# A change to a kernel

A Trainium2 kernel in raw Bass. Each change is traced through the code before it is run; then its result is given, and at the end why.

## The inputs

From the reference program:

~~~python
D_MODEL = 1024
BATCH = 1
SEQ = 512
DEPTH = 1
D_MIX = D_MODEL
D_HG = D_MIX // 2
HG_HEAD_DIM = 128
HG_HEADS = D_HG // HG_HEAD_DIM
D_RG = D_MIX - D_HG
RG_BLOCKS = 8
RG_BLOCK_DIM = D_RG // RG_BLOCKS
RG_CONV_W = 4
RG_CONV_LEFT = RG_CONV_W // 2
RG_C = 8.0
D_FF = 2816
CHUNK = 64
EPS = 1e-6
N_MOD = 9
IN_COLS = 5 * D_HG + 2 * D_RG
kernel_name = "hymba_hgrn2_rglru_macaron_adaln"
~~~

The reference program's inputs, by name, type and shape:

~~~text
x: float32 [1, 512, 1024]
c: float32 [1, 1024]
w_ada: float32 [1, 1024, 9216]
b_ada: float32 [1, 9216]
ffn1_norm: float32 [1, 1024]
ffn1_w1: float32 [1, 1024, 2816]
ffn1_w3: float32 [1, 1024, 2816]
ffn1_w2: float32 [1, 2816, 1024]
mix_norm: float32 [1, 1024]
w_in: float32 [1, 1024, 3584]
hg_lb_fwd: float32 [2, 512]
hg_lb_bwd: float32 [2, 512]
hg_out_norm: float32 [1, 128]
rg_conv_w: float32 [1, 4, 512]
rg_conv_b: float32 [1, 512]
rg_wa_fwd: float32 [1, 8, 64, 64]
rg_ba_fwd: float32 [1, 512]
rg_wx_fwd: float32 [1, 8, 64, 64]
rg_bx_fwd: float32 [1, 512]
rg_lam_fwd: float32 [1, 512]
rg_wa_bwd: float32 [1, 8, 64, 64]
rg_ba_bwd: float32 [1, 512]
rg_wx_bwd: float32 [1, 8, 64, 64]
rg_bx_bwd: float32 [1, 512]
rg_lam_bwd: float32 [1, 512]
w_out: float32 [1, 1024, 1024]
ffn2_norm: float32 [1, 1024]
ffn2_w1: float32 [1, 1024, 2816]
ffn2_w3: float32 [1, 1024, 2816]
ffn2_w2: float32 [1, 2816, 1024]
final_norm: float32 [1024]
~~~

## The kernel

This version passes the check below. Parts that the changes do not touch are left out, as marked.

~~~python
from contextlib import ExitStack
from itertools import islice
import numpy as np
import concourse.bass as bass
from concourse import mybir
F32 = mybir.dt.float32
F32R = mybir.dt.float32r
U8 = mybir.dt.uint8
ALU = mybir.AluOpType
ACT = mybir.ActivationFunctionType
P = 128
HALF = P // 2
T = 512
HT = T // 2
D = 1024
FF = 2816
KD = D // P
KF = FF // P
TC = T // P
HEADS = 4
RT = 4
N_MOD = 9
EPS = 1e-6
UNIT = KD * P
# ... lines 25 to 30 left out
PLAIN = 4
U_FFN1 = 0
U_DOWN1 = U_FFN1 + 2 * PLAIN
U_MIX = U_DOWN1 + KF
N_Z = 28
U_OUT = U_MIX + N_Z
# ... lines 37 to 40 left out
PAIRS = (KF - PLAIN) // 2
# ... lines 42 to 57 left out
DOWN_ROWS, MIX_ROWS = 40, 8
# ... lines 59 to 67 left out
def build(nc, xt, wu, ws, wada, c_rows, vecs_in, bd_in, consts_in, out):
    with ExitStack() as ctx:
        place = [nc.sbuf_base + (-nc.sbuf_base) % 64]
        def at(name, shape, dt, offset):
            n = int(np.prod(shape[1:])) * (1 if dt == U8 else 4)
            return nc.alloc_sbuf_tensor_at(name, shape, dt, offset=offset), offset + (n + 63) // 64 * 64
        def sb(name, shape, dt=F32):
            t, place[0] = at(name, shape, dt, place[0])
            return t
        def on_line(offset, phase):
            return offset + (phase - offset) % LINES
        def sem(name):
            return ctx.enter_context(nc.semaphore(name))
        x = sb("x", [P, KD, T])
        h_at = place[0]
        hhi = sb("hhi", [P, KD, T], F32R)
        hlo = sb("hlo", [P, KD, T], F32R)
# ... lines 85 to 92 left out
        whi, wlo = whiw[0][:, :, 0:UNIT], wlow[0][:, :, 0:UNIT]
        hi4, lo4 = (w[0][:, :, 0:UNIT].rearrange("p u (q n) -> p u q n", q=2) for w in (hi4w, lo4w))
        vecs = sb("vecs", [P, N_VEC])
        ident = sb("ident", [P, P])
        ones = sb("ones", [P, P])
        epst = sb("epst", [P, 1])
        cs32 = sb("cs32", [P, KD, COLUMNS])
        mods = sb("mods", [P, N_MOD * KD])
        scale = sb("scale", [P, 3 * KD])
        gates = sb("gates", [P, 3 * KD])
        rms = sb("rms", [P, TC])
        rinv = sb("rinv", [P, TC])
        tmp = sb("tmp", [P, 2, T])
        small = sb("small", [P, 136])
        sp4, nsp4 = small[:, 0:8], small[:, 8:16]
        lbm, omh = small[:, 16:24], small[:, 24:32]
# ... lines 109 to 114 stand in the diff
        raw2, off = at("raw2", [P, 2, UNIT], F32, off)
        rows, _ = at("rows", [P, 2, T], F32, off)
        sq, _ = at("sq", [P, 4, T], F32, arena + 2 * KF * T * 4)
        outt, _ = at("outt", [P, KD, T], F32, h_at)
        off = arena
        ghi2, _ = at("ghi2", [P, KF, T], F32R, off)
        forms, off = at("forms", [P, 4, 2, KD // 2 * HT], F32R, off + PLAIN * T * 4)
        xs, off = at("xs", [P, 2, T], F32, off)
        sraw_a0, off = at("sraw_a0", [P, 4, T], F32, off)
# ... lines 124 to 129 stand in the diff
        lox, off = at("lox", [P, 3, T], F32R, on_line(off, PHASE + 192))
        sraw_a = (sraw_a0, raw[:].rearrange("p u (q n) -> p (u q) n", q=2))
        sraw_b = (sraw_b0, sraw_b1)
        g2_at = on_line(off, PHASE)
        g2, off = at("g2", [P, KF, T], F32, g2_at)
        glo2, _ = at("glo2", [P, KF, T], F32R, g2_at)
        h32, t_at = at("h32", [P, KD, T], F32, g2_at + PLAIN * T * 4)
# ... lines 137 to 143 left out
        p1c, off = at("p1c", [P, 2, HT], F32, c_at)
        u2, off = at("u2", [P, HT], F32, off)
        u34, off = at("u34", [P, 2, HT], F32, off)
# ... lines 147 to 152 stand in the diff
        vn, off = at("vn", [P, TC, T], F32, off)
        pt, off = at("pt", [P, TC * TC, P], F32, off)
        w3, off = at("w3", [P, 2, 3, T], F32, off)
# ... lines 156 to 161 left out
        tot, off = at("tot", [P, 2, TC], F32, off)
        etot, off = at("etot", [P, 2, 2, TC], F32, off)
        lgend, off = at("lgend", [P, TC], F32, off)
        masks, _ = at("masks", [P, 5, 32], U8, off)
        fine, _ = at("fine", [P, TC, 32], F32, off + 192)
# ... lines 167 to 182 left out
        psum = ctx.enter_context(nc.psum_tensor("psum", [P, 8, T], F32))
        bank = [psum[:, b, :] for b in range(8)]
        def modq(q):
            return bank[6][:, 4 + 4 * q:8 + 4 * q]
# ... lines 187 to 195 stand in the diff
            return sq if n == 2 else sq2
        def half_sums(n, hf):
            return bank[6 + hf][:, 0:2]
        def half_rb(n, hf):
            return bank[6 + hf][:, 0:HT]
        def half_out(n, d, hf):
# ... lines 202 to 209 stand in the diff
            return X_AT[n] + d + 1 + 2 * hf
        def scaled(n, d):
            if n == 2 and d % 3 == 2:
                return csum[:, 0:T]
# ... lines 214 to 227 left out
        hi_done, lo_done, unit_used = sem("hi_done"), sem("lo_done"), sem("unit_used")
        ones_set, cs_done, small_done = sem("ones_set"), sem("cs_done"), sem("small_done")
        ada_added, mod_ready = sem("ada_added"), sem("mod_ready")
        cols_ready = sem("cols_ready")
        c_loaded, csr_loaded, csr_done = sem("c_loaded"), sem("csr_loaded"), sem("csr_done")
        sq_done, sq_added, sq_used = sem("sq_done"), sem("sq_added"), sem("sq_used")
# ... lines 234 to 237 left out
        silu_done, gate_prod, ghi_done, glo_done = sem("silu_done"), sem("gate_prod"), sem("ghi_done"), sem("glo_done")
        half_done, x_part = sem("half_done"), sem("x_part")
# ... lines 240 to 244 left out
        g2hi_done, g2lo_done = sem("g2hi_done"), sem("g2lo_done")
        h32_done, t32_done, fhi_done, flo_done = sem("h32_done"), sem("t32_done"), sem("fhi_done"), sem("flo_done")
        x_ready, out_ready, stored = sem("x_ready"), sem("out_ready"), sem("stored")
# ... lines 248 to 253 stand in the diff
        rg_step, rg_scanned = sem("rg_step"), sem("rg_scanned")
        clamped, k_done, ln_done = sem("clamped"), sem("k_done"), sem("ln_done")
        cum_step, cum_ready, tot_ready, etot_done = sem("cum_step"), sem("cum_ready"), sem("tot_ready"), sem("etot_done")
# ... lines 257 to 265 left out
        def mod(name, i=0, n=1):
            m = MODS.index(name) * KD + i
            return mods[:, m:m + n]
        SHIFT = ("sh1", "sh2", "sh3")
        STEPS = 4 + len(LEVELS)
        COARSE = (3, 4)
        W = 32
# ... lines 273 to 321 left out
        def _(sp_):
# ... lines 323 to 339 left out
            def unit_pair(j):
                for s in range(2):
                    sp_.wait_ge(lo_done, 2 * j + (s - 1))
# ... lines 343 to 352 left out
            for n in range(2):
# ... lines 354 to 356 left out
                if n == 0:
                    sp_.wait_ge(lo_done, 5)
# ... lines 359 to 361 left out
                sp_.wait_ge(lo_done, u_down)
# ... lines 363 to 372 left out
                for d in range(KD):
                    sp_.wait_ge(out_ready, KD * hf + d + 1)
                    sp_.dma_start(out[d * P:(d + 1) * P, cols(hf)], outt[:, d, cols(hf)]).then_inc(stored, 16)
# ... lines 376 to 381 stand in the diff
                    pool.wait_ge(sq_done, SQUARES_AT[n] + 4)
                    nc.gpsimd.tensor_tensor(sq[:, 0:2, :], sq[:, 0:2, :], sq[:, 2:4, :], ALU.add).then_inc(sq_added, 1)
                    pool.wait_ge(sq_added, ADDED_AT[n] + 1)
                    nc.gpsimd.tensor_tensor(sq[:, 0, :], sq[:, 0, :], sq[:, 1, :], ALU.add).then_inc(sq_added, 1)
# ... lines 386 to 395 stand in the diff
                               ).then_inc(sum_loaded[s], 16)
            def long_sums(j, s):
                if not (opens(j) and s == 0):
                    pool.wait_ge(slo_done, 8 * j + (4 * s - 1))
                pool.wait_ge(sum_loaded[s], 16 * j + 16)
                nc.gpsimd.tensor_tensor(xs[:, 0, :], sraw_a[s][:, 2, :], sraw_a[s][:, 0, :], ALU.add).then_inc(xs_done, 1)
                pool.wait_ge(third_loaded[s], 16 * j + 16)
                pool.wait_ge(xs_done, 4 * j + (2 * s + 1))
                nc.gpsimd.tensor_tensor(xs[:, 1, :], xs[:, 0, :], sraw_b[s][:], ALU.add).then_inc(xs_done, 1)
# ... lines 405 to 417 stand in the diff
                    pool.wait_ge(ada_added, r - 3)
                pool.dma_start(ada[r % 4][:], wada[16 + r]).then_inc(ada_loaded[r % 4], 16)
            def down_rows(n):
                pool.wait_ge(slo_done, 4 * GROUPS * (n + 1))
                pool.dma_start(csr[:], c_rows).then_inc(csr_loaded, 16)
                first, behind = (0, DOWN_ROWS) if n == 0 else (DOWN_ROWS + MIX_ROWS, 8 * (N_MOD - 2))
                for r in range(first, behind):
# ... lines 425 to 427 left out
                    if r == 28:
                        add_squares(1, 0)
            up_sums(0)
            down_rows(0)
            add_squares(1, 1)
            pool.wait_ge(unit_used, U_MIX)
            pool.wait_ge(sq_used, USED_AT[2])
# ... lines 435 to 443 left out
            for r in range(DOWN_ROWS, DOWN_ROWS + MIX_ROWS):
                load_row(r)
            for ct in range(RT):
# ... lines 447 to 454 stand in the diff
            add_squares(3, 1)
        @block.scalar
        def _(act):
            def hi(j, slot):
                act.wait_ge(raw_loaded[slot], 16 if isinstance(j, int) and j == 0 else 16 * j)
                if not (isinstance(j, int) and j == 0):
                    act.wait_ge(unit_used, 2 * j + (slot - 1))
                nc.scalar.activation(whi[:, slot, :], raw[:, slot, :], ACT.Copy).then_inc(hi_done, 1)
            def hi_u(u):
                if u < N_UNITS:
# ... lines 465 to 472 stand in the diff
            def root_half(n, hf):
                act.wait_ge(sq_used, USED_AT[n] + 3 + hf)
# ... lines 475 to 481 stand in the diff
                nc.scalar.activation(sq0[:, d, :], x[:, d, :], ACT.Square).then_inc(sq_done, 1)
            def hi_extra(slot):
                act.wait_ge(extra_loaded[slot], 16)
                nc.scalar.activation(whi2[:, slot, :], raw2[:, slot, :], ACT.Copy).then_inc(hi_done, 1)
            def h_copy(n, d):
                nc.scalar.activation(h32[:, d, :], scaled(n, d), ACT.Identity, bias=mod(SHIFT[n], d)).then_inc(h32_done, 1)
            def first_h(d):
                act.wait_ge(block_ready, 2 * (d // 2) + 1)
                act.wait_ge(htmp_done, d + 1)
                nc.scalar.activation(hhi[:, d, :], tmp[:, d % 2, :], ACT.Identity, bias=mod("sh1", d)).then_inc(hhi_done, 1)
            def rows_copy(q):
# ... lines 493 to 495 left out
                nc.scalar.activation(rows[:, q % 2, :], bank[4], ACT.Copy).then_inc(rows_copied, 1)
            def h_upper(n, d, hf=0):
                act.wait_ge(htmp_done, tile_at(n, d, hf))
                at_ = cols(hf) if n == 1 and d < 4 else slice(0, T)
                nc.scalar.activation(hhi[:, d, at_], scaled(n, d)[:, at_], ACT.Identity,
                                     bias=mod(SHIFT[n], d)).then_inc(hhi_done, 1)
            def turn(n, u):
# ... lines 503 to 512 left out
                if n == 1:
                    h_upper(n, 3, 0)
                    hi_u(u + 1)
                root_half(n, 1)
                if n == 1:
                    for d in range(KD):
                        h_upper(n, d, 1)
                        if d == 4:
                            hi_u(u + 2)
            def hi_second(slot):
                act.wait_ge(raw_loaded[slot], 32)
                act.wait_ge(unit_used, slot + 1)
                nc.scalar.activation(whi[:, slot, :], raw[:, slot, :], ACT.Copy).then_inc(hi_done, 1)
            def up_step(n, f, fp, i):
# ... lines 527 to 533 stand in the diff
                elif f:
                    hi_second(0)
                act.wait_ge(unit_used, 2 * j + 1)
                if n or f:
                    act.wait_ge(gate_prod, f + PLAIN * n)
                nc.scalar.activation(silu_of, bank[fp], ACT.Silu).then_inc(silu_done, 1)
                if is_last:
                    group_upper(PAIRS * n, 0, 0)
                    group_upper(PAIRS * n, 0, 1)
                elif not is_early:
                    hi(j + 1, 1)
                elif f:
                    hi_second(1)
                act.wait_ge(gate_prod, f + (PLAIN * n + 1))
                nc.scalar.activation(ghi2[:, f, :], g32_of, ACT.Copy).then_inc(ghi_done, 1)
            def group_upper(j, s, part):
                if opens(j) and s == 0:
                    if part < 2:
                        act.wait_ge(unit_used, DOWN_AT[j // PAIRS] - 1 + part)
                else:
                    act.wait_ge(prod_done, 14 * j + (7 * s - (5, 3, 1, 0)[part]))
                if part == 3:
                    act.wait_ge(third_loaded[s], 16 * j + 16)
                if part < 2:
                    act.wait_ge(sum_loaded[s], 16 * j + 16)
                    src, dst = sraw_a[s][:, 2 * part:2 * part + 2, :], hi4[:, part]
                elif part == 2:
                    act.wait_ge(xs_done, 4 * j + (2 * s + 2))
                    src, dst = xs[:], hix[:, 0:2, :]
                else:
                    src, dst = sraw_b[s][:], hix[:, 2, :]
                nc.scalar.activation(dst, src, ACT.Copy).then_inc(shi_done, 1)
            def first_copy(j, s):
# ... lines 567 to 569 left out
                nc.scalar.activation(p1c[:, s, :], sum_bank(0, s), ACT.Copy).then_inc(p1_copied, 1)
            def group_silu(j):
                act.wait_ge(prod_done, 14 * j + 7)
                if opens(j):
                    act.wait_ge(gate_prod, PLAIN * (j // PAIRS + 1))
                else:
                    act.wait_ge(g2_done, 2 * j)
                nc.scalar.activation(silu2[:, 0:HT], sum_bank(6, 0), ACT.Silu).then_inc(silu2_done, 1)
# ... lines 578 to 603 left out
            def ffn_up(n):
                j0 = PAIRS * n
# ... lines 606 to 683 left out
            def z_post(m):
# ... lines 685 to 692 left out
                src = z_bank(m)
# ... lines 694 to 700 left out
                else:
# ... lines 702 to 704 left out
                    slot = {"f": 0, "q": 1, "b": 2}[what]
                    nc.scalar.activation(w3[:, i % 2, slot, :], src, ACT.Tanh, scale=0.5).then_inc(z_evac, 1)
            def logs(h):
                if h:
                    act.wait_ge(cum_ready, 2 * h)
                for lane in range(2):
                    c = 4 * lane + h
                    act.wait_ge(clamped, 2 * h + lane + 1)
                    nc.scalar.activation(lg[:, 517 * lane:517 * lane + T], w3[:, h % 2, 2 * lane, :], ACT.Ln,
                                         bias=lbm[:, c:c + 1], scale=omh[:, c:c + 1]).then_inc(ln_done, 1)
                for lane in range(2):
# ... lines 716 to 718 left out
                    nc.scalar.activation(k, k, ACT.Identity, bias=omk[:, c:c + 1],
                                         scale=nomh[:, c:c + 1]).then_inc(k_done, 1)
            def gate_post(dr, ct):
# ... lines 722 to 725 left out
                nc.scalar.activation(ra[:, ct, :], bank[gate_bank(dr, ct)], ACT.Tanh, bias=half_b[:, gi:gi + 1],
                                     scale=0.5).then_inc(gate_evac, 1)
                nc.scalar.activation(ri[:, ct, :], bank[gate_bank(dr, ct) + 1], ACT.Tanh, bias=half_b[:, 8 + gi:9 + gi],
                                     scale=0.5).then_inc(gate_evac, 1)
                act.wait_ge(gate_evac, 2 * gi + 1)
                nc.scalar.activation(rt[:, ct, :], ra[:, ct, :], ACT.Tanh, bias=sp4[:, gi:gi + 1],
                                     scale=sp4[:, gi:gi + 1]).then_inc(tanh_done, 1)
# ... lines 733 to 739 left out
            def rg_exp(dr, ct):
                gi = RT * dr + ct
                act.wait_ge(tanh_done, gi + 1)
                nc.scalar.activation(ra[:, ct, :], ra[:, ct, :], ACT.Exp, bias=nsp4[:, gi:gi + 1],
                                     scale=nsp4[:, gi:gi + 1]).then_inc(a_done, 1)
# ... lines 745 to 771 left out
            def decay_far(h):
                act.wait_ge(qk_done, 10 * h + 2)
                act.wait_ge(etot_done, h + 1)
                for i, (e, lane, c, by) in enumerate(((0, 0, 3, 2), (1, 0, 0, 1), (1, 1, 0, 1), (0, 1, 3, 2))):
                    ins = nc.scalar.activation(far[:, i, :], qk[:, e, lane, c * P:(c + 1) * P], ACT.Copy,
                                               scale=etot[:, h % 2, lane, by:by + 1])
                ins.then_inc(far_done, 1)
            def block_copy(h, s):
# ... lines 780 to 782 left out
                src = score_bank(h, s)
# ... lines 784 to 787 left out
                else:
                    p4 = pt[:].rearrange("p (a b) t -> p a b t", a=TC)
                    dst = {1: p4[:, 0:2, 2:4, :], 2: p4[:, 2:4, 0:2, :], 3: pt[:, 0:16:5, :]}[s]
                    src = (src.rearrange("p (b t) -> p b t", b=4) if s == 3
# ... lines 792 to 802 left out
            def o_root(h):
                act.wait_ge(osum_done, h + 1)
                nc.scalar.activation(rms[:], sums(4), ACT.Sqrt, bias=epst[:],
                                     scale=1.0 / P).then_inc(orms_done, 1)
# ... lines 807 to 809 left out
            def y_upper(k):
# ... lines 811 to 815 left out
                src = hr[:, k, :] if k < RT else on[:, k - RT, :]
# ... lines 817 to 839 left out
            for r in range(HEADS):
# ... lines 841 to 849 left out
                for g, steps in enumerate(STEPS_AT[r == 3]):
# ... lines 851 to 891 left out
                    if r == 3:
                        if g and g % 2 == 0:
                            hi_u(U_OUT + g // 2 + 1)
                        if g == 1:
                            y_upper(2)
                            y_upper(3)
                        if g == 2:
                            y_upper(4)
# ... lines 900 to 918 stand in the diff
        def _(dve):
            def lo(j, slot):
                dve.wait_ge(hi_done, 2 * j + (slot + 1))
                nc.vector.tensor_tensor(wlo[:, slot, :], raw[:, slot, :], whi[:, slot, :],
                                        ALU.subtract).then_inc(lo_done, 1)
            def lo_u(u):
                if u < N_UNITS:
                    lo(u // 2, u % 2)
            def ada_row(r):
# ... lines 928 to 930 left out
                if k == 0 and r:
                    dve.wait_ge(mod_ready, r // 8)
                nc.vector.tensor_tensor_reduce(ada[r % 4][:], ada[r % 4][:], csr[:], 1.0, 0.0, ALU.mult, ALU.add,
                                               modt[:, k:k + 1]).then_inc(ada_added, 1)
                if k == 7:
                    j = r // 8 + 2
                    dve.wait_ge(ada_added, r + 1)
                    nc.vector.tensor_tensor(mods[:, 8 * j:8 * j + 8], modt[:],
                                            vecs[:, 8 * j + VEC["b_ada"]:8 * j + VEC["b_ada"] + 8], ALU.add).then_inc(mod_ready, 1)
            def add_first_squares(i):
                dve.wait_ge(sq_done, 4 * i + 4)
                a = 4 * i
                nc.vector.tensor_tensor(sq0[:, a:a + 2, :], sq0[:, a:a + 2, :], sq0[:, a + 2:a + 4, :], ALU.add
                                        ).then_inc(sq_added, 1)
                dve.wait_ge(sq_added, 2 * i + 1)
                nc.vector.tensor_tensor(sq0[:, a, :], sq0[:, a, :], sq0[:, a + 1, :], ALU.add).then_inc(sq_added, 1)
            def rows_add(q):
                dve.wait_ge(rows_done, 2 * q + 2)
                dve.wait_ge(rows_copied, q + 1)
                nc.vector.tensor_tensor(rows[:, q % 2, :], rows[:, q % 2, :], bank[5], ALU.add).then_inc(rows_added, 1)
# ... lines 951 to 957 left out
            def block_columns(q):
                if q == LAST:
                    dve.wait_ge(late_added, 4)
                    src = modt[:, 0:4]
                else:
                    dve.wait_ge(block_summed, q + 1)
                    src = modq(q)
# ... lines 965 to 979 left out
            def first_lower(d):
                dve.wait_ge(hhi_done, d + 1)
                nc.vector.scalar_tensor_tensor(hlo[:, d, :], tmp[:, d % 2, :], mod("sh1", d), hhi[:, d, :], ALU.add,
                                               ALU.subtract).then_inc(hlo_done, 1)
            def lower_extra(slot):
                dve.wait_ge(hi_done, 3 + slot)
                nc.vector.tensor_tensor(wlo2[:, slot, :], raw2[:, slot, :], whi2[:, slot, :], ALU.subtract
                                        ).then_inc(lo_done, 1)
# ... lines 988 to 993 left out
            def h_scaled(n, d, hf=0):
# ... lines 995 to 1000 left out
                elif n != 2 and d >= 2:
                    dve.wait_ge(hlo_done, tile_at(n, d - 2, 1 if d >= 4 else hf))
                by = scale[:, KD * n + d:KD * n + d + 1]
                if n == 2:
                    nc.vector.scalar_tensor_tensor(scaled(n, d), x[:, d, :], by, rb(n), ALU.mult, ALU.mult
                                                   ).then_inc(htmp_done, 1)
                elif d >= 4:
                    two = [t.rearrange("p (h t) -> p h t", h=2) for t in (tmp[:, d % 2, :], x[:, d, :])]
                    nc.vector.scalar_tensor_tensor(two[0], two[1], by, psum[:, 6:8, 0:HT], ALU.mult, ALU.mult
                                                   ).then_inc(htmp_done, 1)
# ... lines 1011 to 1016 stand in the diff
                nc.vector.scalar_tensor_tensor(hlo[:, d, at_], scaled(n, d)[:, at_], mod(SHIFT[n], d), hhi[:, d, at_], ALU.add,
                                               ALU.subtract).then_inc(hlo_done, 1)
            def first_turn(u):
# ... lines 1020 to 1025 left out
                lo_u(u)
# ... lines 1027 to 1034 left out
                lo_u(u + 1)
                for d in range(KD + 1):
                    if d == 6:
                        lo_u(u + 2)
                    if d < KD:
                        h_scaled(1, d, 1)
                    if d:
                        h_lower(1, d - 1, 1)
            def up_step(n, f, fp, i):
# ... lines 1044 to 1051 stand in the diff
                dve.wait_ge(silu_done, f + (PLAIN * n + 1))
                if after_first:
                    dve.wait_ge(glo_done, f + PLAIN * n)
                nc.vector.tensor_tensor(g32_of, silu_of, bank[2 + fp], ALU.mult).then_inc(gate_prod, 1)
                if is_last:
                    group_lower(PAIRS * n, 0, 1)
                elif after_first:
                    lo(j + 1, 1)
                dve.wait_ge(ghi_done, f + (PLAIN * n + 1))
                nc.vector.tensor_tensor(glo2[:, f, :], g32_of, ghi2[:, f, :], ALU.subtract).then_inc(glo_done, 1)
            def update(n, d, src):
                if n == 1:
                    dve.wait_ge(unit_used, U_OUT + max(OUT_BLOCKS.index((KD - 1, d)) // 8 + 1, 5 + (d > 1)))
                else:
                    dve.wait_ge(unit_used, DOWN_AT[n // 2] + HALF_UNITS
                                + (0 if d < 4 else PAIR_UNITS + d - 3))
                nc.vector.scalar_tensor_tensor(x[:, d, :], src, gates[:, KD * n + d:KD * n + d + 1], x[:, d, :],
                                               ALU.mult, ALU.add).then_inc(x_ready, 1)
            def update_part(n, d):
                dve.wait_ge(unit_used, DOWN_AT[n // 2] + HALF_UNITS + PAIR_UNITS)
                nc.vector.scalar_tensor_tensor(x[:, d, :], bank[d - 4], gates[:, KD * n + d:KD * n + d + 1], x[:, d, :],
                                               ALU.mult, ALU.add).then_inc(x_part, 1)
            def update_half(n, d, hf):
                if hf == 0:
                    dve.wait_ge(half_done, n + d - 5)
                else:
                    dve.wait_ge(unit_used, DOWN_AT[n // 2] + HALF_UNITS + PAIR_UNITS + d - 3)
                dve.wait_ge(x_part, n + d - 5)
                nc.vector.scalar_tensor_tensor(x[:, d, cols(hf)], half_out(n + 1, d, hf), gates[:, KD * n + d:KD * n + d + 1],
                                               x[:, d, cols(hf)], ALU.mult, ALU.add).then_inc(x_ready, 1)
            def gate_columns(n):
                dve.wait_ge(mod_ready, (1, 4, 7)[n])
                nc.vector.tensor_scalar(gates[:, KD * n:KD * n + KD], mod(("g1", "g2", "g3")[n], 0, KD), (0.5, 1.0, 0.5)[n], None,
                                        ALU.mult).then_inc(cols_ready, 1)
            def scale_columns(n):
                dve.wait_ge(mod_ready, (3, 6)[n - 1])
# ... lines 1088 to 1120 left out
            def group_lower(j, s, part):
# ... lines 1122 to 1124 left out
                if part < 2:
                    src, up, dst = sraw_a[s][:, 2 * part:2 * part + 2, :], hi4[:, part], lo4[:, part]
                elif part == 2:
                    src, up, dst = xs[:], hix[:, 0:2, :], lox[:, 0:2, :]
                else:
                    src, up, dst = sraw_b[s][:], hix[:, 2, :], lox[:, 2, :]
# ... lines 1131 to 1165 left out
            def token_sum(i, a, b):
                f, t = FORM_ORDER[i]
                dst = t32[:, t, :].rearrange("p (k t) -> p k t", t=HT)
# ... lines 1169 to 1203 left out
            def ffn_up(n):
                j0 = PAIRS * n
# ... lines 1206 to 1297 left out
            def convolve(ct):
                dve.wait_ge(z_evac, ct + 1)
                dve.wait_ge(rxp_zero, 2)
                for j in range(4):
                    tap = vec("conv_w", 4 * j + ct)
                    src = rxp[:, ct, j:j + T]
# ... lines 1304 to 1333 left out
            def z_post(m):
                what, i = Z_UNITS[m]
                lo_u(U_MIX + m + 2)
                if what in "qg":
                    dst = w3[:, i % 2, 1, :] if what == "q" else sg[:, i, :]
# ... lines 1339 to 1407 left out
            def mask_in_block(h, s):
# ... lines 1409 to 1411 left out
                src = score_bank(h, s)[:, 0:TC * W].rearrange("p (b t) -> p b t", b=TC)
# ... lines 1413 to 1435 left out
            def y_lower(k):
                dve.wait_ge(yhi_done, k + 1)
                src = hr[:, k, :] if k < RT else on[:, k - RT, :]
# ... lines 1439 to 1467 left out
            for r in range(HEADS):
# ... lines 1469 to 1543 left out
                else:
                    o_norm(2)
                    lo_u(U_OUT + 4)
            y_lower(6)
            rms_inverse(3, orms_done, orinv_done)
# ... lines 1549 to 1561 stand in the diff
                if d < KD:
# ... lines 1563 to 1568 stand in the diff
                if d == 0:
                    dve.wait_ge(rb_done, ROOTS_AT[3] + hf + 1)
                nc.vector.scalar_tensor_tensor(outt[:, d, cols(hf)], x[:, d, cols(hf)], vec("norm3", d), half_rb(3, hf),
# ... lines 1572 to 1585 left out
        def _(pe):
            def three(dst, slot, col, rhi, rlo, start, stop, up=whi, low=wlo):
                a, b = up[:, slot, col:col + P], low[:, slot, col:col + P]
                nc.tensor.matmul(dst, a, rhi, start=start, stop=False)
                nc.tensor.matmul(dst, a, rlo, start=False, stop=False)
# ... lines 1591 to 1606 stand in the diff
                for s in range(2):
                    pe.wait_ge(lo_done, 2 * j + (s + 1))
                    if not (isinstance(f, int) and f < 2) or n:
                        pe.wait_ge((silu_done, gate_prod)[s], f + (PLAIN * n - 1))
                    for k in range(KD):
                        ins = three(bank[2 * s + fp], s, k * P, hhi[:, k, :], hlo[:, k, :], k == 0, k == KD - 1)
                    ins.then_inc(unit_used, 1)
            def down_unit(n, half, slot, rhs, first, last, wait_for):
                wait_for()
                for t in range(2):
                    rhi, rlo = rhs(t)
                    for d in range(4):
                        ins = three(bank[(4, 0)[half] + d], slot, (4 * t + d) * P, rhi, rlo, first and t == 0,
                                    last and t == 1 and (half == 0 or d >= 2))
                ins.then_inc(unit_used, 1)
            def rhs_of(n, k):
                return lambda t: tuple(g[:, bass.ds(k + t, 1), :].rearrange("p a t -> p (a t)") for g in (ghi2, glo2))
            def product(j, s, i):
                first = opens(j)
                if i == 0:
                    if not first:
                        pe.wait_ge((silu2_done, g2_done)[s], 2 * j - 1)
                    elif s:
                        pe.wait_ge(gate_prod, PLAIN * (j // PAIRS + 1))
# ... lines 1631 to 1638 left out
                if i == 4 and first and s == 0:
                    pe.wait_ge(gate_prod, PLAIN * (j // PAIRS + 1))
# ... lines 1641 to 1644 left out
                dst = sum_bank(i, s)
# ... lines 1646 to 1663 left out
            def ffn_down(n):
                u0 = DOWN_AT[n]
                behind = PAIRS * (n + 1)
# ... lines 1667 to 1677 left out
                def wait_second():
                    pe.wait_ge(lo_done, u + 1)
                    pe.wait_ge(g2_done, 2 * behind)
                down_unit(n, 1, u % 2, rhs_of(n, 0), True, False, wait_second)
                with pe.Fori(0, (PAIR_UNITS - 3) // 2) as i:
                    for s in range(2):
                        v = u + 1 + s
                        def wait_in(v=v):
                            pe.wait_ge(lo_done, 2 * i + (v + 1))
                        down_unit(n, 1, v % 2, rhs_of(n, 4 * i + (2 + 2 * s)), False, False, wait_in)
                for s in range(2):
                    v = u0 + HALF_UNITS + PAIR_UNITS - 2 + s
                    def wait_pair(v=v):
                        pe.wait_ge(lo_done, v + 1)
# ... lines 1692 to 1695 left out
                def last_blocks(d, hf, ks):
                    v = unit_of(d)
                    if (d, hf) == (7, 1):
                        pe.wait_ge(x_ready, x_at(norm, 6))
# ... lines 1700 to 1703 left out
                for d in (4, 5):
                    pe.wait_ge(lo_done, unit_of(d) + 1)
                    for k in range(8):
                        rhi, rlo = rhs_of(n, KF - 8 + k)(0)
                        ins = three(bank[d - 4], unit_of(d) % 2, k * P, rhi, rlo, False, k == 7)
                    ins.then_inc(unit_used, 1)
                    if d == 4:
                        norm_sums(norm, 0)
                for d in (6, 7):
                    pe.wait_ge(lo_done, unit_of(d) + 1)
                    last_blocks(d, 0, range(8)).then_inc(half_done, 1)
                    if d == 7:
                        norm_sums(norm, 1)
                last_blocks(6, 1, range(4))
                half_sums_of(norm, 0)
                last_blocks(6, 1, range(4, 8)).then_inc(unit_used, 1)
# ... lines 1720 to 1739 stand in the diff
                for slot in (2, 3):
                    for c in (2 * hf, 2 * hf + 1):
                        ins = nc.tensor.matmul(half_sums(n, hf)[:, c % 2:c % 2 + 1], squares(n)[:, slot, c * P:(c + 1) * P], ones[:, 0:1],
                                               start=False, stop=(slot == 3), skip_group_check=True)
                ins.then_inc(sq_used, 1)
# ... lines 1745 to 1751 left out
            def keep_busy(b, n):
                for _ in range(n):
                    nc.tensor.matmul(bank[b][:, 0:P], ident[:], ones[:], start=True, stop=True)
# ... lines 1755 to 1759 left out
            def norm_rb(n):
                pe.wait_ge(rinv_done, ROOTS_AT[n] + 1)
                spread_roots(rb(n)).then_inc(rb_done, 1)
# ... lines 1763 to 1832 left out
            def z_half(m, part, hf=0):
# ... lines 1834 to 1837 left out
                if what == "v":
# ... lines 1839 to 1841 left out
                    for c in range(TC) if i >= 2 else (2 * hf, 2 * hf + 1):
                        dst, cc = bank[V_BANK[c]], slice(c * P, (c + 1) * P)
# ... lines 1844 to 1860 left out
            def gate_sums(dr, ct):
# ... lines 1862 to 1869 left out
                for w in range(2):
                    for a in (0, HALF):
                        b = a if w == 0 else HALF - a
                        src = (xc[:, ct, :], xsw[:, gi % 2, :])[w]
# ... lines 1874 to 1876 left out
            def scores(h, s):
# ... lines 1878 to 1884 left out
                dst = score_bank(h, s)
# ... lines 1886 to 1939 left out
            def out_blocks(first, behind):
                for n in range(first, behind):
                    k, o = OUT_BLOCKS[n]
                    u = U_OUT + n // 8
                    if n % 8 == 0:
                        pe.wait_ge(lo_done, u + 1)
                    if n == OUT_BLOCKS.index((0, 6)):
                        pe.wait_ge(on_done, HEADS)
                    if n == 0:
                        pe.wait_ge(z_evac, EVACS[-1])
                        pe.wait_ge(gate_evac, 16)
                    if n == OUT_BLOCKS.index((0, 4)):
                        evac_wait(pe, 3, STEPS - 1)
                    if o == 0:
                        pe.wait_ge(y_ready, k + 1)
                    ins = three(bank[o], u % 2, n % 8 * P, yhi[:, k, :], ylo[:, k, :], k == 0, k == KD - 1)
                    if n % 8 == 7:
                        ins.then_inc(unit_used, 1)
# ... lines 1958 to 1991 left out
            o_rb(2)
            pv(3)
            out_blocks(24, 26)
# ... lines 1995 to 2009 stand in the diff
            half_sums_of(3, 1)
            keep_busy(2, 4)
            half_rb_of(3, 1)
# ... lines 2013 to 2019 left out
def _quarters(w):
    b = w[:, PLAIN * P:].reshape(2, KD // 2, P, PAIRS, 2, P).transpose(3, 4, 0, 2, 1, 5).reshape(PAIRS, 2, 2, P, T)
# ... lines 2022 to 2081 left out
~~~

## The check

Each version is built for the chip and then run in the instruction-level simulator with its race detector on. The run must end, and the outputs must be finite and agree with the reference within bounds. A version can fail by a data race, a semaphore race, a deadlock, NaN or inf, wrong values, a read of memory that it has not written, or a refusal by the build. The simulator fills memory that was never written with NaN and refuses most reads of bytes that still belong to an earlier tile.

## Change 1, to the kernel above

~~~diff
--- before.py
+++ after.py
@@ -109,6 +109,9 @@
         nomh, omk = small[:, 120:128], small[:, 128:136]
         half_b, half_gain = small[:, 56:72], small[:, 72:73]
         modt = sb("modt", [P, KD])
+        sh_parts = sb("sh_parts", [P, KD, 2], F32R)
+        sh_pair = sb("sh_pair", [P, 2, 2])
+        sh_sum = sb("sh_sum", [P, 2])
         arena = on_line(place[0], PHASE)
         off = arena
         early, off = at("early", [P, BLOCKS, KD, T], F32, off)
@@ -124,6 +127,7 @@
         sraw_b0, off = at("sraw_b0", [P, T], F32, off)
         sraw_b1, off = at("sraw_b1", [P, T], F32, off)
         csr, _ = at("csr", [P, D], F32, off - 4 * D)
+        uhi, ulo = (at(f"u{part}", [P, KD, T], F32R, arena + (PLAIN + KD * p) * T * 4)[0] for p, part in enumerate(("hi", "lo")))
         ada = tuple(at(f"ada{i}", [P, D], F32, a)[0] for i, a in
                     enumerate((off - 12 * D, off - 8 * D, off, off + 4 * D)))
         hix, off = at("hix", [P, 3, T], F32R, on_line(off, PHASE + 64))
@@ -147,6 +151,7 @@
         csum, off = at("csum", [P, 2 * T], F32, off)
         silu2, off = at("silu2", [P, 2 * T], F32, off)
         silu_of, g32_of = silu2[:, 0:T], csum[:, 0:T]
+        third_of = p1c[:].rearrange("p u t -> p (u t)")
         yhi, _ = at("yhi", [P, KD, T], F32R, h_at)
         ylo, _ = at("ylo", [P, KD, T], F32R, h_at + KD * T * 4)
         off = arena
@@ -187,9 +192,9 @@
         def of_block(t, q):
             return t[:, 0:2 * KD].rearrange("p (m d) -> p m d", m=2)[:, :, 2 * q:2 * q + 2]
         def sums(n):
-            return bank[(6, 7, 0, 7, 7)[n]][:, 0:TC]
+            return bank[(6, 7, 4, 7, 7)[n]][:, 0:TC]
         def rb(n):
-            return bank[(7, 7, 1, 7, 7)[n]]
+            return bank[(7, 7, 5, 7, 7)[n]]
         def cols(hf):
             return slice(hf * HT, hf * HT + HT)
         def squares(n):
@@ -202,8 +207,10 @@
             return bank[(4, 5, 3, 4)[2 * hf + d - 6]][:, 0:HT]
         V_BANK = (2, 5, 3, 4)
         SQUARES_AT = (0, 8, 18, 26)
-        ADDED_AT = (0, 4, 7, 11)
-        USED_AT = (0, 3, 7, 10)
+        ADDED_AT = (0, 4, 7, 13)
+        USED_AT = (0, 3, 7, 8)
+        SLOT2 = (0, 1, 2, 3, 2, 3, 1, 3)
+        FREED2 = (0, 0, 0, 0, 1, 1, 2, 3)
         ROOTS_AT = (0, 1, 3, 4)
         X_AT = (0, 0, 10, 18)
         def x_at(n, d, hf=0):
@@ -248,6 +255,9 @@
         masks_set = sem("masks_set")
         v_copied, z_evac, rxp_zero = sem("v_copied"), sem("z_evac"), sem("rxp_zero")
         conv_step, xc_ready = sem("conv_step"), sem("xc_ready")
+        uhi_done, ulo_done = sem("uhi_done"), sem("ulo_done")
+        sh_hi_done, sh_lo_done, sh_multiplied = sem("sh_hi_done"), sem("sh_lo_done"), sem("sh_multiplied")
+        sh_copied, sh_added, first_scaled = sem("sh_copied"), sem("sh_added"), sem("first_scaled")
         xsw_loaded = [sem(f"xsw_loaded{i}") for i in range(2)]
         gates_summed, gate_evac, tanh_done, a_done = sem("gates_summed"), sem("gate_evac"), sem("tanh_done"), sem("a_done")
         a2_done, one_a2, root_done = sem("a2_done"), sem("one_a2"), sem("root_done")
@@ -376,6 +386,13 @@
             sp_.wait_ge(stored, 16 * 2 * KD)
         @block.gpsimd
         def _(pool):
+            def add_third_squares():
+                for i, (dst, src, behind) in enumerate(((slice(0, 2), slice(2, 4), 4), (0, 1, 4), (2, 3, 6), (0, 2, 6),
+                                                        (0, 1, 7), (0, 3, 8))):
+                    pool.wait_ge(sq_done, SQUARES_AT[2] + behind)
+                    if i:
+                        pool.wait_ge(sq_added, ADDED_AT[2] + i)
+                    nc.gpsimd.tensor_tensor(sq[:, dst, :], sq[:, dst, :], sq[:, src, :], ALU.add).then_inc(sq_added, 1)
             def add_squares(n, part):
                 sq = squares(n)
                 if part == 0:
@@ -386,10 +403,6 @@
                 else:
                     pool.wait_ge(sq_done, SQUARES_AT[n] + 6)
                     nc.gpsimd.tensor_tensor(sq[:, 0, :], sq[:, 0, :], sq[:, 1, :], ALU.add).then_inc(sq_added, 1)
-                    if n == 2:
-                        pool.wait_ge(sq_done, SQUARES_AT[n] + 7)
-                        pool.wait_ge(sq_added, ADDED_AT[n] + 3)
-                        nc.gpsimd.tensor_tensor(sq[:, 0, :], sq[:, 0, :], sq[:, 2, :], ALU.add).then_inc(sq_added, 1)
             def add_fourth(j, s):
                 pool.wait_ge(base_loaded[s], 32 * j + 32)
                 pool.dma_start(sraw_a[s][:, 1:3, :], twice(quarter(j, s, 3)), accum_op=ALU.add
@@ -405,13 +418,13 @@
             def up_sums(n):
                 j0 = PAIRS * n
                 add_fourth(j0, 0)
+                long_sums(j0, 0)
                 add_fourth(j0, 1)
-                long_sums(j0, 0)
                 with pool.Fori(j0, j0 + PAIRS - 1) as j:
+                    long_sums(j, 1)
                     add_fourth(j + 1, 0)
-                    long_sums(j, 1)
+                    long_sums(j + 1, 0)
                     add_fourth(j + 1, 1)
-                    long_sums(j + 1, 0)
                 long_sums(j0 + PAIRS - 1, 1)
             def load_row(r):
                 if r % (DOWN_ROWS + MIX_ROWS) >= 4:
@@ -447,8 +460,7 @@
                 square_a(0, ct)
             for ct in range(RT):
                 square_a(1, ct)
-            add_squares(2, 0)
-            add_squares(2, 1)
+            add_third_squares()
             up_sums(1)
             down_rows(1)
             add_squares(3, 0)
@@ -465,8 +477,19 @@
                     hi(u // 2, u % 2)
             def square(n, d):
                 act.wait_ge(x_ready, x_at(n, d))
-                act.wait_ge(sq_used, USED_AT[n] + (d >= 4))
-                nc.scalar.activation(squares(n)[:, d % 4, :], x[:, d, :], ACT.Square).then_inc(sq_done, 1)
+                if n == 2 and d >= 4:
+                    act.wait_ge(sq_added, ADDED_AT[n] + FREED2[d])
+                else:
+                    act.wait_ge(sq_used, USED_AT[n] + (d >= 4))
+                slot = SLOT2[d] if n == 2 else d % 4
+                nc.scalar.activation(squares(n)[:, slot, :], x[:, d, :], ACT.Square).then_inc(sq_done, 1)
+            def u_upper(d):
+                act.wait_ge(x_ready, x_at(2, d))
+                nc.scalar.activation(uhi[:, d, :], x[:, d, :], ACT.Copy, scale=scale[:, 2 * KD + d:2 * KD + d + 1]
+                                     ).then_inc(uhi_done, 1)
+            def shift_upper():
+                act.wait_ge(mod_ready, 5)
+                nc.scalar.activation(sh_parts[:, :, 0], mod("sh3", 0, KD), ACT.Copy).then_inc(sh_hi_done, 1)
             def square_half(n, d, hf):
                 act.wait_ge(x_ready, x_at(n, d, hf))
                 nc.scalar.activation(squares(n)[:, d % 4, cols(hf)], x[:, d, cols(hf)], ACT.Square).then_inc(sq_done, 1)
@@ -475,7 +498,7 @@
                 nc.scalar.activation(rms[:, 2 * hf:2 * hf + 2], half_sums(n, hf), ACT.Sqrt, bias=epst[:],
                                      scale=1.0 / D).then_inc(rms_done, 1)
             def root(n):
-                act.wait_ge(sq_used, USED_AT[n] + 3)
+                act.wait_ge(sq_used, USED_AT[n] + (1 if n == 2 else 3))
                 nc.scalar.activation(rms[:], sums(n), ACT.Sqrt, bias=epst[:], scale=1.0 / D).then_inc(rms_done, 1)
             def first_square(d):
                 act.wait_ge(x_loaded[d // 2], 16)
@@ -527,7 +550,15 @@
                 j = (U_FFN1, U_FFN2)[n] // 2 + 2 * i + fp
                 is_early = n == 0 and f < 2
                 is_last = f == PLAIN - 1
-                if is_last:
+                if n and f == 0:
+                    act.wait_ge(first_scaled, 1)
+                    act.wait_ge(sh_added, 1)
+                    nc.scalar.activation(silu_of, silu_of, ACT.Silu, bias=sh_sum[:, 0:1]).then_inc(silu_done, 1)
+                    hi(j + 2, 0)
+                    act.wait_ge(gate_prod, PLAIN + 1)
+                    nc.scalar.activation(ghi2[:, f, :], g32_of, ACT.Copy).then_inc(ghi_done, 1)
+                    return
+                if is_last or n and f == 1:
                     pass
                 elif not is_early:
                     hi(j + 1, 0)
@@ -900,19 +931,23 @@
                             y_upper(5)
             o_copy(3)
             y_upper(6)
+            shift_upper()
             o_root(3)
             hi_u(U_OUT + 5)
             y_upper(7)
             for d in range(KD):
                 if d in (0, 2, 4):
                     hi_u(U_OUT + 6 + d // 2)
-                if d == KD - 1:
-                    hi_u(U_OUT + 9)
+                u_upper(d)
                 square(2, d)
+            hi_u(U_OUT + 9)
             root(2)
+            hi_u(U_OUT + 10)
             for d in range(KD):
                 h_upper(2, d)
                 h_copy(2, d)
+                if d == 4:
+                    hi_u(U_OUT + 11)
             ffn_up(1)
             ffn_down(1)
         @block.vector
@@ -1011,6 +1046,14 @@
                 else:
                     nc.vector.scalar_tensor_tensor(tmp[:, d % 2, cols(hf)], x[:, d, cols(hf)], by, half_rb(n, hf), ALU.mult,
                                                    ALU.mult).then_inc(htmp_done, 1)
+            def u_lower(d):
+                dve.wait_ge(uhi_done, d + 1)
+                nc.vector.scalar_tensor_tensor(ulo[:, d, :], x[:, d, :], scale[:, 2 * KD + d:2 * KD + d + 1], uhi[:, d, :], ALU.mult,
+                                               ALU.subtract).then_inc(ulo_done, 1)
+            def shift_lower():
+                dve.wait_ge(sh_hi_done, 1)
+                nc.vector.tensor_tensor(sh_parts[:, :, 1], mod("sh3", 0, KD), sh_parts[:, :, 0], ALU.subtract
+                                        ).then_inc(sh_lo_done, 1)
             def h_lower(n, d, hf=0):
                 dve.wait_ge(hhi_done, tile_at(n, d, hf))
                 at_ = cols(hf) if n == 1 and d < 4 else slice(0, T)
@@ -1044,8 +1087,26 @@
                 j = (U_FFN1, U_FFN2)[n] // 2 + 2 * i + fp
                 after_first = n or f
                 is_last = f == PLAIN - 1
+                if n and f == 0:
+                    dve.wait_ge(sh_multiplied, 2)
+                    nc.vector.tensor_copy(sh_pair[:], psum[:, 6:8, 0:2]).then_inc(sh_copied, 1)
+                    nc.vector.tensor_tensor(silu_of, rb(2), bank[0], ALU.mult).then_inc(first_scaled, 1)
+                    dve.wait_ge(sh_copied, 1)
+                    nc.vector.tensor_tensor(sh_sum[:], sh_pair[:, :, 0], sh_pair[:, :, 1], ALU.add).then_inc(sh_added, 1)
+                    nc.vector.tensor_tensor(third_of, rb(2), bank[2], ALU.mult).then_inc(first_scaled, 1)
+                    dve.wait_ge(first_scaled, 2)
+                    dve.wait_ge(sh_added, 1)
+                    dve.wait_ge(silu_done, PLAIN + 1)
+                    nc.vector.scalar_tensor_tensor(g32_of, third_of, sh_sum[:, 1:2], silu_of, ALU.add, ALU.mult
+                                                   ).then_inc(gate_prod, 1)
+                    lo(j + 2, 0)
+                    dve.wait_ge(ghi_done, PLAIN + 1)
+                    nc.vector.tensor_tensor(glo2[:, f, :], g32_of, ghi2[:, f, :], ALU.subtract).then_inc(glo_done, 1)
+                    return
                 if is_last:
                     group_lower(PAIRS * n, 0, 0)
+                elif n and f == 1:
+                    pass
                 elif after_first:
                     lo(j + 1, 0)
                 dve.wait_ge(unit_used, 2 * j + 2)
@@ -1549,13 +1610,19 @@
             o_norm(3)
             lo_u(U_OUT + 5)
             y_lower(7)
+            shift_lower()
             gate_columns(1)
             scale_columns(2)
             dve.wait_ge(cols_ready, 4)
             for d in range(KD):
                 if d in (0, 4, 7):
                     lo_u(U_OUT + (6 if d == 0 else 7 if d == 4 else 8))
+                if d == KD - 1:
+                    u_lower(d - 1)
                 update(1, d, bank[d])
+                if 0 < d < KD - 1:
+                    u_lower(d - 1)
+            u_lower(KD - 1)
             lo_u(U_OUT + 9)
             rms_inverse(2, rms_done, rinv_done, ROOTS_AT[2])
             for d in range(KD + 1):
@@ -1563,6 +1630,8 @@
                     h_scaled(2, d)
                 if d:
                     h_lower(2, d - 1)
+                if d in (2, 6):
+                    lo_u(U_OUT + 10 + d // 4)
             ffn_up(1)
             ffn_down(1)
             def final(d, hf):
@@ -1591,16 +1660,35 @@
                 return nc.tensor.matmul(dst, b, rhi, start=False, stop=stop)
             def up_step(n, f, fp, i):
                 j = (U_FFN1, U_FFN2)[n] // 2 + 2 * i + fp
-                if isinstance(f, int) and f == 0:
-                    for t in range(KD + 2):
-                        for s, k in ((0, t), (1, t - 2)):
+                if n and f == 0:
+                    for s in range(2):
+                        pe.wait_ge(lo_done, 2 * j + 1 + s)
+                        for k in range(KD):
+                            if s == 0:
+                                if k == KD - 1:
+                                    third_norm_sums()
+                                pe.wait_ge(ulo_done, k + 1)
+                            three(bank[2 * s], s, k * P, uhi[:, k, :], ulo[:, k, :], k == 0, k == KD - 1)
+                        pe.wait_ge(sh_lo_done, 1)
+                        for k in range(KD):
+                            nc.tensor.matmul(bank[6 + s][:, 0:2], whi[:, s, k * P:k * P + P], sh_parts[:, k, :], start=k == 0,
+                                             stop=False)
+                            ins = nc.tensor.matmul(bank[6 + s][:, 0:2], wlo[:, s, k * P:k * P + P], sh_parts[:, k, :], start=False,
+                                                   stop=k == KD - 1)
+                        ins.then_inc(unit_used, 1)
+                        if s == 0:
+                            norm_rb(2)
+                    return
+                if n and f == 1:
+                    for t in range(KD + 4):
+                        for s, k in ((0, t), (1, t - 4)):
                             if not 0 <= k < KD:
                                 continue
                             if k == 0:
                                 pe.wait_ge(lo_done, 2 * j + 1 + s)
                             if s == 0:
                                 pe.wait_ge(hlo_done, tile_at(2, k, 0))
-                            ins = three(bank[2 * s], s, k * P, hhi[:, k, :], hlo[:, k, :], k == 0, k == KD - 1)
+                            ins = three(bank[2 * s + 1], s, k * P, hhi[:, k, :], hlo[:, k, :], k == 0, k == KD - 1)
                             if k == KD - 1:
                                 ins.then_inc(unit_used, 1)
                     return
@@ -1720,20 +1808,21 @@
                 last_blocks(7, 1, range(2))
                 half_rb_of(norm, 0)
                 last_blocks(7, 1, range(2, 8)).then_inc(unit_used, 1)
+            def third_norm_sums():
+                pe.wait_ge(sq_added, ADDED_AT[2] + 6)
+                for c in range(TC):
+                    ins = nc.tensor.matmul(sums(2)[:, c:c + 1], sq[:, 0, c * P:(c + 1) * P], ones[:, 0:1], start=(c == 0),
+                                           stop=True, skip_group_check=True)
+                ins.then_inc(sq_used, 1)
             def norm_sums(n, part):
                 if part == 0:
                     pe.wait_ge(x_ready, x_at(n, 3))
-                    if n != 2:
-                        pe.wait_ge(x_part, n + 1)
-                if part < 2:
-                    pe.wait_ge(sq_added, ADDED_AT[n] + 2 + (2 if n == 2 else 1) * part)
-                else:
-                    pe.wait_ge(sq_done, SQUARES_AT[n] + 8)
+                    pe.wait_ge(x_part, n + 1)
+                pe.wait_ge(sq_added, ADDED_AT[n] + 2 + part)
                 for c in range(TC):
-                    dst = sums(2)[:, c:c + 1] if n == 2 else half_sums(n, c // 2)[:, c % 2:c % 2 + 1]
-                    ins = nc.tensor.matmul(dst, squares(n)[:, (0, 0, 3)[part], c * P:(c + 1) * P], ones[:, 0:1],
-                                           start=(part == 0 and c % (4 if n == 2 else 2) == 0), stop=(part == 2),
-                                           skip_group_check=True)
+                    dst = half_sums(n, c // 2)[:, c % 2:c % 2 + 1]
+                    ins = nc.tensor.matmul(dst, squares(n)[:, 0, c * P:(c + 1) * P], ones[:, 0:1],
+                                           start=(part == 0 and c % 2 == 0), stop=False, skip_group_check=True)
                 ins.then_inc(sq_used, 1)
             def half_sums_of(n, hf):
                 pe.wait_ge(sq_done, SQUARES_AT[n] + 8 + 2 * hf)
@@ -1995,15 +2084,7 @@
             o_sums(3)
             out_blocks(26, 28)
             o_rb(3)
-            out_blocks(28, 58)
-            norm_sums(2, 0)
-            out_blocks(58, 64)
-            norm_sums(2, 1)
-            keep_busy(2, 3)
-            norm_sums(2, 2)
-            keep_busy(2, 3)
-            norm_rb(2)
-            keep_busy(2, 11)
+            out_blocks(28, 64)
             ffn_up(1)
             ffn_down(1)
             keep_busy(2, 4)
~~~

### Trace

1. The hunks, in order.
- SBUF: `sh_parts` [P,8,2] F32R, `sh_pair`, `sh_sum` are added before `arena`. `uhi`, `ulo` are overlaid at arena + (4 + 8p)·2048 bytes. `third_of` is a view of `p1c`.
- Constants: `sums(2)` moves from bank 0 to bank 4 and `rb(2)` from bank 1 to bank 5. `ADDED_AT[3]` is 13, `USED_AT[3]` is 8, and `SLOT2` and `FREED2` are new.
- Eight semaphores: `uhi_done`, `ulo_done`, `sh_hi_done`, `sh_lo_done`, `sh_multiplied`, `sh_copied`, `sh_added`, `first_scaled`.
- GpSimd: `add_third_squares` replaces two `add_squares(2, ...)` calls, and `up_sums` reorders `long_sums` against `add_fourth`.
- ScalarE: `square` gets new slots and waits, `u_upper` and `shift_upper` are new, `root(2)` waits one count, and `up_step` gets an `n and f == 0` branch. The weight splits `hi_u(U_OUT + 9..11)` move.
- VectorE: `u_lower`, `shift_lower`, a matching `up_step` branch, and moved `lo_u` calls.
- TensorE: `up_step` for n = 1 computes f = 0 from `uhi`/`ulo` and shift products in banks 6 and 7. f = 1 takes the interleaved form. `third_norm_sums` is new, and the tail loses its `norm_sums(2, ...)`, `norm_rb(2)` and `keep_busy` calls.

2. Does the square tree keep its slots apart? Base is `ADDED_AT[2]` = 7. Add 0 needs four squares and yields 8, freeing slots 2 and 3. Squares 4 and 5 go to slots 2 and 3 after count 8. Add 1 yields 9, freeing slot 1; square 6 goes there after `FREED2[6]` = 2, which is 9. Add 2 folds slot 3 into slot 2 at 10; square 7 takes slot 3 after 10. Adds 3, 4 and 5 bring the count to 13, which is `ADDED_AT[2] + 6` and `ADDED_AT[3]`. Each add also waits for its predecessor through `pool.wait_ge(sq_added, ADDED_AT[2] + i)`. The counts agree.

3. Sums counter: `third_norm_sums` raises `sq_used` once, 7 to 8; `root(2)` waits `USED_AT[n] + 1` = 8, and `USED_AT[3]` = 8. The four removed matmul groups raised it three times, and no printed n = 2 wait still asks for 9 or 10. Consistent.

4. Are banks 4 and 5 free for the sums and the broadcast? `third_norm_sums` waits for `sq_added` 13, hence all eight squares, hence `x_ready` for d = 7, hence every `update(1, d, bank[d])`. `norm_rb(2)` follows it on TensorE and waits for `rinv_done`. Both banks have been read out by then. In s = 0, bank 0 is first written after `ulo_done` 1; `u_lower(0)` is issued after `update(1, 1, ...)` and needs `uhi_done` 1, which follows `x_ready` for d = 0. That orders the read of bank 0 before the write.

5. Bytes of `uhi`/`ulo`: arena + 8192 to arena + 40960. `forms` starts at arena + PLAIN·T·4 = 8192 and is 4·2·1024·4 = 32768 bytes, so the overlay matches it exactly and ends where `xs` begins. Whoever fills `forms` in `ffn_up(1)` must come after TensorE's f = 0 reads; those lines are left out.

6. Pool reorder: `long_sums(j0, 0)` uses `sum_loaded[0]`, raised by `add_fourth(j0, 0)` just before it. Inside the loop `long_sums(j, 1)` uses the `add_fourth(j, 1)` issued at the end of the previous trip, or before the loop on the first. The `xs_done` order (j,0), (j,1), (j+1,0) is unchanged. The loads these adds wait for sit on lines left out; no printed line forms a cycle.

7. Do the weight splits for f = 0 arrive? TensorE waits for units U_OUT+8 and U_OUT+9. VectorE issues `lo_u(U_OUT + 8)` at d = 7 and `lo_u(U_OUT + 9)` after `u_lower(7)`. ScalarE issues `hi_u(U_OUT + 8)` at d = 4 and `hi_u(U_OUT + 9)` after all squares. The sums and `root(2)` do not depend on U_OUT+10, whose `hi_u` comes after `root(2)`; it needs `unit_used` for U_OUT+8, and TensorE raises that at the end of s = 0 without waiting for ScalarE's later work. This part moves on.

8. Each new semaphore against its increments.
- `uhi_done`: eight in `u_upper`. `ulo_done`: eight in `u_lower`.
- `sh_hi_done`: one in `shift_upper`. `sh_lo_done`: one in `shift_lower`, which TensorE waits for.
- `sh_copied`, `sh_added`: one each in VectorE's branch. `first_scaled`: two there.
- `sh_multiplied`: declared by `sem("sh_multiplied")` and waited for by `dve.wait_ge(sh_multiplied, 2)`. Which instruction raises it? By its name it should be the shift matmuls in banks 6 and 7. Their loop ends in `ins.then_inc(unit_used, 1)`, once for s = 0 and once for s = 1. No added line contains `then_inc(sh_multiplied, ...)`, and the name is new in this diff, so an untouched left-out line cannot be using it. The value stays 0.

9. Following that to the stop. VectorE reaches `up_step(1, 0, 0, ...)` and waits for 2 on a semaphore at 0. The copy from banks 6 and 7, both `first_scaled` increments, `sh_added` and the sixth-stage `gate_prod` sit behind that wait. ScalarE's f = 0 branch waits `act.wait_ge(first_scaled, 1)` and never passes, so `silu_done` stays at 4. TensorE can go through f = 1, whose hidden-state waits are met by `h_lower(2, ...)` before `ffn_up(1)`. At f = 2 it waits on `silu_done` for f + PLAIN·n − 1 = 5, which never comes. The final outputs depend on `ffn_down(1)`, so `stored` cannot reach 16·2·KD and the SP queue hangs too.

10. Could `unit_used` stand in for it? They are different semaphores, and VectorE's line names `sh_multiplied`. Nothing in the branch substitutes one for the other.

11. Operand rules for the new instructions: the VectorE products read `rb(2)` and `bank[0]`, or `rb(2)` and `bank[2]`. Both tensor inputs lie in PSUM. The Trainium skill's PSUM page allows a VectorE instruction at most one tensor input from PSUM and says that a second is read as zeros with no error reported. On a chip this would spoil the values, but these two products stand behind the wait of step 8 and never execute. Whether the build refuses that form is not shown by any printed line; the stated consequence is a silent zero.

12. Weighing. The missing increment is certain on every schedule, and it stops VectorE before the two-PSUM-input products run. The unseen writes to `forms` remain a possibility only. The forecast is a hang in the second feed-forward's first step, with VectorE, ScalarE and then TensorE stuck on counts that cannot arrive.

Verdict before the run: it deadlocks (chance of passing: 4 in 100).

### Result

The version was refused by the build.

~~~text
AssertionError: tensor_tensor: in0 and in1 cannot both be in PSUM; an instruction reads at most one non-scalar input from PSUM (copy one to SBUF first)
  line 953, in build: @block.vector
  line 1635, in _: ffn_up(1)
  line 1268, in ffn_up: up_step(n, f, f % 2, f // 2)
  line 1093, in up_step: nc.vector.tensor_tensor(silu_of, rb(2), bank[0], ALU.mult).then_inc(first_scaled, 1)
~~~

## Trying a fix

Step 11 found this: in the message, line 1093 multiplies `rb(2)`, `in0`, by `bank[0]`, `in1`, both in PSUM; the `third_of` product repeats it. One SBUF copy of `rb(2)` serves both. Step 8's unraised `sh_multiplied` needs the wait on `unit_used` at `2 * j + 2`.

~~~diff
--- before.py
+++ after.py
@@ -257,5 +257,5 @@
         conv_step, xc_ready = sem("conv_step"), sem("xc_ready")
         uhi_done, ulo_done = sem("uhi_done"), sem("ulo_done")
-        sh_hi_done, sh_lo_done, sh_multiplied = sem("sh_hi_done"), sem("sh_lo_done"), sem("sh_multiplied")
+        sh_hi_done, sh_lo_done = sem("sh_hi_done"), sem("sh_lo_done")
         sh_copied, sh_added, first_scaled = sem("sh_copied"), sem("sh_added"), sem("first_scaled")
         xsw_loaded = [sem(f"xsw_loaded{i}") for i in range(2)]
@@ -552,5 +552,5 @@
                 is_last = f == PLAIN - 1
                 if n and f == 0:
-                    act.wait_ge(first_scaled, 1)
+                    act.wait_ge(first_scaled, 2)
                     act.wait_ge(sh_added, 1)
                     nc.scalar.activation(silu_of, silu_of, ACT.Silu, bias=sh_sum[:, 0:1]).then_inc(silu_done, 1)
@@ -1089,11 +1089,14 @@
                 is_last = f == PLAIN - 1
                 if n and f == 0:
-                    dve.wait_ge(sh_multiplied, 2)
+                    dve.wait_ge(unit_used, 2 * j + 2)
                     nc.vector.tensor_copy(sh_pair[:], psum[:, 6:8, 0:2]).then_inc(sh_copied, 1)
-                    nc.vector.tensor_tensor(silu_of, rb(2), bank[0], ALU.mult).then_inc(first_scaled, 1)
+                    nc.vector.tensor_copy(third_of, rb(2)).then_inc(first_scaled, 1)
+                    dve.wait_ge(first_scaled, 1)
+                    nc.vector.tensor_tensor(silu_of, third_of, bank[0], ALU.mult).then_inc(first_scaled, 1)
                     dve.wait_ge(sh_copied, 1)
                     nc.vector.tensor_tensor(sh_sum[:], sh_pair[:, :, 0], sh_pair[:, :, 1], ALU.add).then_inc(sh_added, 1)
-                    nc.vector.tensor_tensor(third_of, rb(2), bank[2], ALU.mult).then_inc(first_scaled, 1)
                     dve.wait_ge(first_scaled, 2)
+                    nc.vector.tensor_tensor(third_of, third_of, bank[2], ALU.mult).then_inc(first_scaled, 1)
+                    dve.wait_ge(first_scaled, 3)
                     dve.wait_ge(sh_added, 1)
                     dve.wait_ge(silu_done, PLAIN + 1)
~~~

Each product now has one PSUM input. `first_scaled` counts copy, first product and second product as 1, 2, 3; ScalarE waits for 2, and VectorE waits between dependent uses of `third_of`. TensorE raises `unit_used` to `2 * j + 2` after both shift groups, without waiting for this VectorE branch, so no cycle forms. The main risk is the unseen reuse of `forms` and of the bytes behind `third_of`; a pass is more likely than not. Chance of passing: 73 in 100.

The patched version passed the check.

The run confirms that the build accepts the patched operands and that the outputs agree with the reference; the patched version was not run on a chip. The patch cures both faults, though the `unit_used` hunk was not tested alone. VectorE now copies `rb(2)` before either product, and ScalarE's Silu waits for the copy and the first product. That the reuse of `forms` and of the bytes behind `third_of` is safe rests on left-out lines; for it only the passing run speaks.

## Why change 1 failed

The deciding rule is the Trainium skill's PSUM page's limit of one PSUM tensor input for a VectorE instruction, which the builder asserts. Before the change, ScalarE's Silu moved `bank[fp]` into SBUF, and VectorE multiplied `silu_of` by `bank[2 + fp]`, its only PSUM input. The second fault, not run here, has its own rule: a wait for a count passes only if some instruction raises that semaphore to it.

On a chip. The build refuses this version, so no program exists and nothing reaches a chip.

The trace in hindsight. Step 11 found the exact operands and the limit, then set them aside because the products "never execute" behind step 8's wait and because no printed line was taken to show a refusal. Step 12 then ranked the hang first. That compared two run-time events, although an operand rule can be tested when the instruction is built, whatever wait precedes it. The check lists "a refusal by the build" and builds each version before running it. The skill page's silent zero describes the hardware; the message shows that the builder asserts.

The surrounding code showed the accepted form: `rows_add` adds SBUF `rows` to `bank[5]`.

Step 8 holds as reading: `sh_multiplied` has a wait and no increment. Step 9 follows that to the right engines but names the wrong wait for TensorE: at f = 2 `pe.wait_ge(lo_done, 2 * j + (s + 1))` stands before the `silu_done` wait, and the `lo(j + 2, 0)` that would meet it sits behind VectorE's stuck wait, so TensorE would stop there first. Step 9 also calls the branch's `gate_prod` the "sixth-stage" one, but it is the fifth: ScalarE waits for it at `PLAIN + 1`. Step 3 counts four removed matmul groups that raised `sq_used`; there were three, `norm_sums(2, 0)`, `norm_sums(2, 1)` and `norm_sums(2, 2)`, each raising it once. That slip leaves its conclusion intact. The hang was not run. The patched version does not have it: the semaphore is gone and `unit_used`, raised by the shift matmuls' last instruction, takes its place.

To carry over. When a change gives a VectorE two-input instruction new operands, resolve each helper such as `rb(2)` to its memory, and rank an operand-rule breach that the build can test ahead of any hang, since the build comes before any wait runs.
